# A change to a kernel

A Trainium2 kernel in raw Bass. Each change is traced through the code before it is run; then its result is given, and at the end why.

## The inputs

From the reference program:

~~~python
D_MODEL = 1024
BATCH = 1
SEQ = 512
DEPTH = 2
HEAD_DIM = 64
N_GROUPS = D_MODEL // HEAD_DIM
N_MEM_HEADS = 4
N_MIX_HEADS = N_GROUPS - N_MEM_HEADS
D_MIX = N_MIX_HEADS * HEAD_DIM
D_MEM = N_MEM_HEADS * HEAD_DIM
CHUNK = 128
Q_BLOCK = 128
N_MEM_TOKENS = 256
D_FF = 4 * D_MODEL
N_A_LAYERS = DEPTH - DEPTH // 2
N_B_LAYERS = DEPTH // 2
DN_ALPHA = (2 * DEPTH) ** 0.25
DN_BETA = (8 * DEPTH) ** -0.25
LN_EPS = 1e-5
kernel_name = "yoco_gmlp_fox_memory_hybrid"
_drawn_inputs = setup_inputs
def setup_inputs(seed: int = 0) -> dict:
    key = jax.random.key(seed)
    ks = jax.random.split(key, 20)
    f32 = jnp.float32
    d = D_MODEL
    nrm = lambda k, shp: jax.random.normal(k, shp, f32)
    x = nrm(ks[0], (BATCH, SEQ, d))
    mem = nrm(ks[1], (BATCH, N_MEM_TOKENS, d))
    a_w_in = nrm(ks[2], (N_A_LAYERS, d, 2 * D_MIX + D_MEM)) * d ** -0.5
    a_sgu_ln_g = 1.0 + 0.02 * nrm(ks[3], (N_A_LAYERS, D_MIX))
    a_sgu_ln_b = 0.02 * nrm(ks[4], (N_A_LAYERS, D_MIX))
    a_w_s = nrm(ks[5], (N_A_LAYERS, N_MIX_HEADS, CHUNK, CHUNK)) * (0.5 * CHUNK ** -0.5)
    a_b_s = 1.0 + 0.02 * nrm(ks[6], (N_A_LAYERS, N_MIX_HEADS, CHUNK))
    kv_wk = nrm(ks[7], (d, D_MIX)) * d ** -0.5
    kv_wv = nrm(ks[8], (d, D_MIX)) * d ** -0.5 * DN_BETA
    kv_wf = nrm(ks[9], (d, N_MIX_HEADS)) * d ** -0.5
    kv_w = jnp.concatenate([kv_wk, kv_wv, kv_wf], axis=-1)
    kv_b_f = jnp.linspace(1.0, 6.0, N_MIX_HEADS, dtype=f32) + 0.01 * nrm(ks[10], (N_MIX_HEADS,))
    b_w_q = nrm(ks[11], (N_B_LAYERS, d, D_MIX + D_MEM)) * d ** -0.5
    mk = nrm(ks[12], (DEPTH, d, D_MEM)) * d ** -0.5
    mv = nrm(ks[13], (DEPTH, d, D_MEM)) * d ** -0.5 * DN_BETA
    mem_w_kv = jnp.concatenate([mk, mv], axis=-1)
    w_o = nrm(ks[14], (DEPTH, D_MIX + D_MEM, d)) * (D_MIX + D_MEM) ** -0.5 * DN_BETA
    ln_g = 1.0 + 0.02 * nrm(ks[15], (DEPTH, 2, d))
    ln_b = 0.02 * nrm(ks[16], (DEPTH, 2, d))
    w_up = nrm(ks[17], (DEPTH, d, D_FF)) * d ** -0.5
    w_down = nrm(ks[18], (DEPTH, D_FF, d)) * D_FF ** -0.5 * DN_BETA
    return {"x": x, "mem": mem, "a_w_in": a_w_in, "a_sgu_ln_g": a_sgu_ln_g,
            "a_sgu_ln_b": a_sgu_ln_b, "a_w_s": a_w_s, "a_b_s": a_b_s,
            "kv_w": kv_w, "kv_b_f": kv_b_f, "b_w_q": b_w_q, "mem_w_kv": mem_w_kv,
            "w_o": w_o, "ln_g": ln_g, "ln_b": ln_b, "w_up": w_up, "w_down": w_down}
def setup_inputs(seed=0):
    import zlib
    import numpy as np
    out = dict(_drawn_inputs(seed))
    spreads = {}
    factors = {'mem': 4.469, 'a_sgu_ln_g': 28.711, 'a_sgu_ln_b': 29.714, 'a_b_s': 8.0, 'mem_w_kv': 3.627}
    for name, (base, spread) in spreads.items():
        noise = np.random.default_rng([zlib.crc32(name.encode()), seed]).standard_normal(out[name].shape)
        drawn = base * np.exp(spread * noise) if base else spread * noise
        out[name] = __import__('jax').numpy.asarray(drawn.astype(out[name].dtype))
    for name, factor in factors.items():
        out[name] = (out[name] * factor).astype(out[name].dtype)
    return out
~~~

## The kernel

This version passes the check below. Parts that the changes do not touch are left out, as marked.

~~~python
from contextlib import ExitStack
import concourse.bass as bass
from concourse import mybir
from concourse.alu_op_type import AluOpType as ALU
ACT = mybir.ActivationFunctionType
AX = mybir.AxisListType
F32 = mybir.dt.float32
F32R = mybir.dt.float32r
P = 128
HALF = P // 2
MASKED = -1.0e37
LN_EPS = 1e-5
class Pos:
    def __init__(self, base, trip=None, step=0):
        self.base, self.trip, self.step = base, trip, step
    def at(self, off=0, mul=1):
        n = self.base * mul + off
        return n if self.trip is None else self.trip * (self.step * mul) + n
    def half(self, off=0):
        n = (self.base + off) // 2
        return n if self.trip is None else self.trip * (self.step // 2) + n
    def plus(self, off):
        return Pos(self.base + off, self.trip, self.step)
    def times(self, mul, off=0):
        return Pos(self.base * mul + off, self.trip, self.step * mul)
    @property
    def slot(self):
        return self.base % 2
# ... lines 29 to 31 left out
def trunk_kernel(nc, x, mem, a_w_in, a_sgu_ln_g, a_sgu_ln_b, a_w_s, a_b_s, kv_w, kv_b_f, b_w_q,
                 mem_w_kv, w_o, ln_g, ln_b, norms, w_up, w_down, out):
    _, T, D = out.shape
    M = mem.shape[2]
    KT = D // P
    TT = T // P
    MT = M // P
    HEADS = a_w_s.shape[1]
    PAIRS = HEADS // 2
    DMIX = HEADS * HALF
# ... lines 42 to 46 left out
    assert (T, D, M, HEADS, FF) == (512, 1024, 256, 12, 4096) and a_w_s.shape[2] == P and x.shape == (P, KT, T)
# ... lines 48 to 56 left out
    G_DN = [[48, 72], [132, 156]]
    B_BQ, G_BQ = 94, 84
    B_FOX, G_FOX = 96, 86
    WHOLE = [4, 6, 4]
# ... lines 61 to 70 stand in the diff
    T_MV = 16
    T_STEP = [0, 1]
    OPEN = 6
    WARM = 13
# ... lines 75 to 81 left out
    with ctx:
        def psum(name):
            return ctx.enter_context(nc.psum_tensor(name, [P, 512], F32))
        def sem(name):
            return ctx.enter_context(nc.semaphore(name))
        base = [(nc.sbuf_base + 63) // 64 * 64]
        def put(name, shape, dtype, offset=None):
            size = 4
            for n in shape[1:]:
                size *= n
            if offset is None:
                offset = base[0]
                base[0] += (size + 63) // 64 * 64
            assert offset + size <= nc.sbuf_usable_end, (name, offset + size)
            return nc.alloc_sbuf_tensor_at(name, shape, dtype, offset=offset)
        K1 = 1024
        X0 = base[0]
        x_hi = put("x_hi", [P, KT, T], F32R)
        x_lo = put("x_lo", [P, KT, T], F32R)
# ... lines 101 to 108 left out
        ident = put("ident", [P, P], F32)
# ... lines 110 to 117 left out
        row_sum = put("row_sum", [P, 16], F32)
        inv_sum = put("inv_sum", [P, 16], F32)
        sgu_stats = put("sgu_stats", [P, TT, PAIRS // 2, 6], F32)
        sgu_mv = put("sgu_mv", [P, TT, 2], F32)
# ... lines 122 to 129 stand in the diff
        top = base[0] + (128 - base[0]) % 512
        mix_hi = put("mix_hi", [P, KT, T], F32R, top)
        mix_lo = put("mix_lo", [P, KT, T], F32R, top + 16 * K1)
        qm = put("qm", [P, 2 * MEMPAIRS, T], F32R, top + 32 * K1)
        A0 = top + 40 * K1
# ... lines 135 to 140 left out
        ws_hi = put("ws_hi", [P, HEADS, P], F32R, A0 + 48 * K1)
        ws_lo = put("ws_lo", [P, HEADS, P], F32R, A0 + 54 * K1)
        bs_raw = put("bs_raw", [P, HEADS, P], F32, top)
        bs_rows = put("bs_rows", [P, HEADS, P], F32R, A0 + 60 * K1)
        gate_even = put("gate_even", [P, 2, 2 * P], F32, A0 + 66 * K1)
        g_all = put("g_all", [P, DMIX], F32, top + 16 * K1)
        b_all = put("b_all", [P, DMIX], F32, top + 19 * K1)
        memt_hi = put("memt_hi", [P, KT, M], F32R, top)
        memt_lo = put("memt_lo", [P, KT, M], F32R, top + 8 * K1)
        mem_raw = put("mem_raw", [P, KT, M], F32, top + 16 * K1)
# ... lines 151 to 153 left out
        ws_raw = put("ws_raw", [P, HEADS, P], F32, top + 22 * K1)
# ... lines 155 to 160 left out
        B0 = A0 + 40 * K1
        pb_hi = [put("pb_hi0", [P, TT + 1, T], F32R, B0), put("pb_hi1", [P, TT, TT + 1, P], F32R, B0)]
        pb_lo = [put("pb_lo0", [P, TT + 1, T], F32R, B0 + 10 * K1), put("pb_lo1", [P, TT, TT + 1, P], F32R, B0 + 10 * K1)]
        pm_hi = put("pm_hi", [P, 2, MT, T], F32R, B0)
# ... lines 165 to 170 stand in the diff
        tri_r = put("tri_r", [P, T], F32R, B0 + 26 * K1)
        f_log = put("f_log", [P, TT, HEADS], F32, B0 + 28 * K1)
        f_abs = put("f_abs", [P, TT, HEADS], F32, B0 + 28 * K1 + 192)
        f_neg = put("f_neg", [P, TT, HEADS], F32, B0 + 28 * K1 + 384)
# ... lines 175 to 180 stand in the diff
        h_lo = put("h_lo", [P, FT, T], F32R, top + 32 * K1)
        L0 = top + 64 * K1
        shift = put("shift", [P, T], F32, L0)
# ... lines 184 to 197 left out
        split_at = [[top + 48 * K1, top + 56 * K1], [low, low + 24 * K1 + 512], [top + 48 * K1, top + 56 * K1]]
        split_hi = [put(f"split_hi{n}{c}", [P, KT, P], F32R, split_at[n][c]) for n in range(3) for c in range(2)]
        split_lo = [put(f"split_lo{n}{c}", [P, KT, P], F32R, split_at[n][c] + 4 * K1) for n in range(3) for c in range(2)]
        lead_hi = put("lead_hi", [P, KT, P], F32R, top + 32 * K1)
        lead_lo = put("lead_lo", [P, KT, P], F32R, top + 36 * K1)
# ... lines 203 to 218 left out
        pv = [psum("pv0"), psum("pv1")]
        rows_of = [sc, tr, pv, proj]
        stat = [sc, pv]
        w_landed = [sem("w_landed0"), sem("w_landed1")]
        w_hi_ready, w_split = sem("w_hi_ready"), sem("w_split")
# ... lines 224 to 250 left out
        inv_done, probs_ready = sem("inv_done"), sem("probs_ready")
        pv_done, mix_hi_ready, mix_ready = sem("pv_done"), sem("mix_hi_ready"), sem("mix_ready")
        vt_done, vt_hi, vt_ready = sem("vt_done"), sem("vt_hi"), sem("vt_ready")
# ... lines 254 to 260 stand in the diff
        sq_ready, sum_added, sq_added = sem("sq_ready"), sem("sum_added"), sem("sq_added")
        stat_done, spread_done = sem("stat_done"), sem("spread_done")
        ln_step, ln_root = sem("ln_step"), sem("ln_root")
# ... lines 264 to 275 left out
            slot = Pos(B_DN[1][1] + k).slot
            return [part[:, slot].rearrange("p k n -> p (k n)") for part in (w_hi, w_lo)]
        block = ctx.enter_context(nc.Block())
# ... lines 279 to 290 stand in the diff
        def raw(b):
            if b.trip is None and 2 <= b.base < OPEN:
                return open_raw[:, b.base - 2]
            return w_raw[:, b.slot]
        def landed(b):
            if b.trip is None and b.base < OPEN:
                return open_landed[b.base - 1], 16
            return w_landed[b.slot], b.half(2 - OPEN) * 16
        def space(b):
            if b.trip is None and b.base < OPEN + 2:
                return max(b.base - OPEN + 1, 0)
            if b.trip is None and b.base in SPLIT_UNITS + [B_WO[1] + 1]:
                return 0
            if b.trip is None and b.base in NEXT_UNITS:
                return b.base - 2
            if b.trip is None and b.base in FREED_UNITS:
                return b.base - 5
            if b.trip is None and b.base in EARLY_UNITS:
# ... lines 309 to 328 left out
        def x32_tile(j):
            if j.trip is None:
                return x32[:, j.base, :]
            return x32[:, bass.ds(j.at(), 1), :].rearrange("p a t -> p (a t)")
        def up_bank(g):
            spare = [G_UP[layer][0] + c for layer in range(2) for c in (1, 2)] + [G_WO[layer] + 2 for layer in range(2)]
            return tr[g.slot] if g.trip is None and g.base in spare else proj[g.slot]
# ... lines 336 to 345 left out
        def stacked(s):
            return not double(s) and s.base < 7
# ... lines 348 to 355 left out
        def fox(s):
            return STEP_FOX <= s.base <= STEP_LAST
        def double(s):
            return s.trip is None and s.base == STEP_B
# ... lines 360 to 392 left out
        def _(sp):
            def load(b, source):
                if b.trip is None and b.base < OPEN:
                    sp.dma_start(raw(b), source).then_inc(landed(b)[0], 16)
                    return
                wait(sp, w_split, b.base - OPEN + 1 if b.trip is None and b.base < OPEN + 2 else b.at(-1))
# ... lines 399 to 437 left out
            for c in range(PAIRS):
# ... lines 439 to 442 left out
                elif c == 1:
                    sp.dma_start(g_all[:, :], a_sgu_ln_g.broadcast_to([P, DMIX])).then_inc(sgu_landed, 16)
                    sp.dma_start(b_all[:, :], a_sgu_ln_b.broadcast_to([P, DMIX])).then_inc(sgu_landed, 16)
# ... lines 446 to 452 left out
                elif c == 3:
                    sp.dma_start(wf_raw[:, :, :], kv_w[:, 2 * DMIX:].rearrange("(k p) n -> p k n", p=P)).then_inc(wf_landed, 16)
                    sp.dma_start(bf_row[:, :], kv_b_f.rearrange("(a n) -> a n", a=1).broadcast_to([P, HEADS])).then_inc(wf_landed, 16)
# ... lines 456 to 483 left out
        def _(pe):
            def products(target, terms, start=True, stop=True):
                for n, (lhs, rhs) in enumerate(terms):
                    last = pe.matmul(target, lhs, rhs, start=start and n == 0,
                                     stop=stop and n == len(terms) - 1)
                return last
# ... lines 490 to 535 left out
            def first_projection():
                bank = proj[0][:, 0:M]
                for half in range(2):
                    tiles = range(half * KT // 2, (half + 1) * KT // 2)
                    pe.wait_ge(w_hi_ready if half else first_hi, 1)
# ... lines 541 to 588 left out
            def scores(s, u):
# ... lines 590 to 593 left out
                if fox(s):
                    c = step_kind(s).slot
                    if u == 0:
                        g = step_kind(s).times(3, G_FOX)
                        for q in (g, g.plus(1)):
                            pe.wait_ge(proj_free[q.slot], Pos(q.base, q.trip, q.step).half(2))
# ... lines 600 to 627 left out
            def attend_pair(s, pair):
# ... lines 629 to 631 left out
                for head in range(2):
                    if pair == 0 and head == 1:
                        pe.wait_ge(f_step, 1)
# ... lines 635 to 674 left out
            def pair_step(s, b=None, g=None, values=None, extra=None):
                mixing = b is not None and s.base < STEP_B
                at = [0, 4, 6] if mixing else [0, 0, 4] if s.base == STEP_B else [0, 3, 6]
                at += [8, 11, 14, 16, 18, 19, 21, 24]
                def filler(n):
                    if b is not None:
                        c = at[n] // KT
                        project(b.plus(c), g.plus(c), x_hi, x_lo, parts=(at[n] - c * KT, at[n + 1] - c * KT))
                    elif extra:
                        for part in extra.get(n, ()):
                            out_start(1, *part)
                for u in range(8):
                    filler(u)
                    if ahead(s):
                        scores(s, u)
                    if u >= 2:
                        turn(s, u - 2)
                    if not ahead(s):
                        scores(s, u)
                    if mixing and u in (4, 7):
                        turn_z(3 * s.base + u // 6)
                    if mixing and s.base and u == 1:
                        turn_z(2)
                attend(s, 0)
                turn(s, 6)
                filler(8)
                turn(s, 7)
                if s.base == STEP_B:
                    cumulate()
                filler(9)
                attend(s, 1)
                if values is not None:
                    turn_values(s, values)
# ... lines 708 to 747 left out
            def out_start(layer, c, n):
                def ready(n):
                    if layer:
                        pe.wait_ge(mix_ready, 2 * STEP_B + n + 1 if n < 2 else 2 * (STEP_FOX + n - 2) + 2)
                        if n >= 2 and stacked(Pos(STEP_FOX + n - 2)):
                            pe.wait_ge(small_added, stacked_at(Pos(STEP_FOX + n - 2), 1))
# ... lines 754 to 779 left out
            def shift_sum(n):
                pe.wait_ge(shift_ready, n + 1)
                products(sc[0][:, :], [(ones_r[:, :], shift_in[:, :])]).then_inc(shift_done, 1)
# ... lines 783 to 847 left out
            def feed_forward(layer):
                for half in range(2):
# ... lines 850 to 884 left out
                    with pe.Fori(0, KT // 2 - 1 - half) as i:
# ... lines 886 to 905 left out
            def spatial_gate():
# ... lines 907 to 909 left out
                for j in range(PAIRS):
                    both = slice(2 * j, 2 * j + 2)
                    for c in range(2):
                        wait(pe, sgu_gated, 2 * (j - 1) + c + 1)
                        twice = bs_rows[:, both].rearrange("p (a h) t -> p a (h t)", a=1).broadcast_to([P, 2, 2 * P])
                        products(sc[c][:, :].rearrange("p (a x) -> p a x", a=2), [(ones_r[:, :], twice)], stop=False)
                        pe.wait_ge(z_ready, j + 1)
                        for n in range(2):
                            own = sc[c][:, n * 2 * P:(n + 1) * 2 * P]
                            zh, zl = z_hi[:, j, 2 * c + n], z_lo[:, j, 2 * c + n]
                            last = products(own, [(zh, ws_hi[:, both]), (zh, ws_lo[:, both]), (zl, ws_hi[:, both])], start=False, stop=n == 1)
                        last.then_inc(sgu_done, 1)
                    out_start(0, 0, j)
                    if j >= 2:
                        out_start(0, 1, j - 2)
            def forget_gate():
# ... lines 926 to 938 stand in the diff
                pe.wait_ge(f_step, 5)
                pe.wait_ge(tri_set, 2)
                pe.wait_ge(exp_done, 8 * STEP_B + 7)
                for t in range(TT):
                    span = tri_r[:, 0:T - t * P]
                    last = products(sc[0][:, t * P:T], [(lf_hi[:, t], span), (lf_lo[:, t], span)],
                                    t == 0, t == TT - 1)
                last.then_inc(cum_done, 1)
            pe.wait_ge(const_r, 2)
            for n in range(WARM):
                pe.matmul(pv[1][:, :].rearrange("p (a n) -> p a n", a=TT), ones_r[:, :],
                          ones_r[:, :].rearrange("p (a n) -> p a n", a=1).broadcast_to([P, TT, P]), start=True, stop=True)
# ... lines 951 to 959 left out
            opening_projection(Pos(B_AQ), Pos(G_AQ), x_hi, x_lo, lambda k: pe.wait_ge(x_hi_ready, k + 1), trunk_ready)
            project(Pos(B_AQ + 1), Pos(G_AQ + 1), x_hi, x_lo)
            pe.wait_ge(const_ready, 4)
            pe.wait_ge(mk_copied, 2 * MEMPAIRS)
            for s in range(2):
                pair_step(Pos(STEP_A + s), Pos(B_AV + 3 * s), Pos(G_AV + 3 * s))
            project(Pos(B_AU), Pos(G_AU), x_hi, x_lo, parts=(0, 3))
            turn_z(PAIRS - 1)
            project(Pos(B_AU), Pos(G_AU), x_hi, x_lo, parts=(3, KT))
            project(Pos(B_AU + 1), Pos(G_AU + 1), x_hi, x_lo)
# ... lines 970 to 976 stand in the diff
                memory_projection(1, first, (0, 2))
                layer_sums(n, 1, True)
                memory_projection(1, first, (2, 5))
# ... lines 980 to 987 left out
            project_two(Pos(B_BQ), Pos(G_BQ), 1)
# ... lines 989 to 992 left out
            pair_step(Pos(STEP_B), Pos(B_FOX), Pos(G_FOX), values=Pos(0))
            with pe.Fori(0, 2) as i:
                for j in range(2):
                    pair_step(Pos(STEP_FOX + j, i, 2), Pos(B_FOX + 3 * (j + 1), i, 6),
                              Pos(G_FOX + 3 * (j + 1), i, 6), values=Pos(j + 1, i, 2))
            pair_step(Pos(7), Pos(B_FOX + 15), Pos(G_FOX + 15), values=Pos(5))
            pair_step(Pos(STEP_LAST), extra={0: [(0, 0)], 1: [(0, 1)], 2: [(0, 2)], 3: [(0, 3)], 4: [(1, 0)], 5: [(0, 4)], 6: [(1, 1)],
# ... lines 1000 to 1005 left out
        def _(act):
            def prepare(b):
                if b.trip is None and b.base >= B_DN[1][1] + 2 * KT:
                    return
                act.wait_ge(*landed(b))
                wait(act, w_used, space(b))
                act.copy(weights(b)[0], raw(b)).then_inc(w_hi_ready, 1)
            def prepare_row(k):
                b = Pos(B_DN[1][1] + k)
                act.wait_ge(*landed(b))
                if k < FT - LATE:
                    act.wait_ge(w_used, B_DN[1][1] + k - 1)
                elif k >= FT - LATE // 2:
                    act.wait_ge(w_used, B_DN[1][1] + k - 1 - LATE // 2)
                act.copy(down_parts(k)[0], w_raw[:, b.slot].rearrange("p k n -> p (k n)")).then_inc(w_hi_ready, 1)
# ... lines 1021 to 1052 left out
            def exponentials(s, u):
# ... lines 1054 to 1057 left out
                if double(s):
# ... lines 1059 to 1064 left out
                act.activation(probs[:, u % 2, 0:n], sc[u % 2][:, 0:n], ACT.Exp, bias=neg_max[:, u:u + 1],
                               scale=-1.0 if fox(s) else 1.0, accum_out=row_sum[:, u:u + 1]).then_inc(exp_done, 1)
# ... lines 1067 to 1070 left out
            def attended(s, head):
                rows = slice(head * HALF, (head + 1) * HALF)
                act.wait_ge(pv_done, s.at(head + 1, 2))
                if double(s):
                    for part in range(2):
                        last = act.copy(mix_hi[own_rows(part), PAIRS + head, :], pv[part][own_rows(part), :])
                    last.then_inc(mix_hi_ready, 1)
                    return
                if stacked(s):
                    wait(act, small_added, stacked_at(s, head, -2))
                    act.copy(small[rows, :], pv[head][other_rows(head), :]).then_inc(small_ready, 1)
                act.copy(mix_hi[rows, bass.ds(step_tile(s), 1), :], pv[head][rows, :].rearrange("p (a t) -> p a t", a=1))\
                    .then_inc(mix_hi_ready, 1)
            def step_projection(s, b, g, c):
                if s.base < STEP_B:
                    wait(act, z_turned, g.base - G_AV - 1)
                plain(b, g, v_tmp[:, g.slot, :])
            def cum_rows(pair):
                act.wait_ge(f_step, 6)
# ... lines 1090 to 1094 left out
            def fox_head(b, g, c, head):
                j, rows = (g.base - G_FOX) // 3 % 2, own_rows(head)
                act.wait_ge(w_used, b.at(1))
                act.activation((qs, ks)[c][rows, j, head, :], proj[g.slot][rows, :], ACT.Copy,
                               scale=(SCALE, 1.0)[c]).then_inc((fox_q_hi, fox_k_hi)[c], 1)
            def pair_step(s, b=None, g=None, values=None, early=None, lead=None):
                mixing = b is not None and s.base < STEP_B
                reading = b is not None and s.base >= STEP_B
# ... lines 1103 to 1111 stand in the diff
                    if ahead(s):
                        exponentials(s, u)
                    if u >= 2:
                        turned_probs(s, u - 2)
                    if not ahead(s):
                        exponentials(s, u)
                    if double(s) and u == 0:
                        act.wait_ge(f_step, 4)
                        act.wait_ge(lf_zeroed, 2)
                        for r in range(0, P, 32):
                            last = act.copy(lf_hi[:, :, r:r + HEADS], f_sp[:, :, :])
                        last.then_inc(f_act, 1)
                    if mixing and u in (2, 5):
                        step_projection(s, b.plus(u // 3), g.plus(u // 3), u // 3)
                    if reading and u == 2:
                        for head in range(2):
                            fox_head(b, g, 0, head)
                    if reading and u in (5, 6):
                        fox_head(b.plus(1), g.plus(1), 1, u - 5)
# ... lines 1131 to 1133 left out
                if double(s):
                    act.wait_ge(cum_done, 1)
                    act.copy(cum[:, :], sc[0][:, :]).then_inc(f_act, 1)
                if lead is not None:
                    prepare(lead)
                if early is not None:
# ... lines 1140 to 1146 stand in the diff
                    act.wait_ge(vt_done, values.at(1))
                    act.copy(value_hi(v_cat[:, values.slot]), by_heads(values_bank(s)[:, :])).then_inc(vt_hi, 1)
            def squares(n, j, g):
                if j.base < 2:
# ... lines 1151 to 1167 left out
            def finish(n, h, tiles):
                own, m = tokens(h), 2 * n + h
                for k in tiles:
                    if shared(h, k):
                        act.wait_ge(fin_shared, shared_at(n, k))
                        act.copy(x_hi[:, k, own], x32[:, k, own]).then_inc(x_hi_ready, 1)
                        continue
                    act.wait_ge(fin_moved, KT * m + k + 1)
                    gain = dict(bias=par[:, 32 + KT * n + k:33 + KT * n + k], scale=par[:, KT * n + k:KT * n + k + 1])
                    if k == 0:
                        act.activation(x_hi[:, k, own], x32[:, k, own], ACT.Identity, **gain).then_inc(x_hi_ready, 1)
                        act.wait_ge(x_hi_ready, KT * (m + 1) + k + 1)
                        act.activation(x32[:, k, own], x32[:, k, own], ACT.Identity, **gain).then_inc(fin_ready, 1)
                    else:
                        act.activation(x32[:, k, own], x32[:, k, own], ACT.Identity, **gain).then_inc(fin_ready, 1)
                        act.wait_ge(fin_ready, fin_at(n, h, k))
                        act.copy(x_hi[:, k, own], x32[:, k, own]).then_inc(x_hi_ready, 1)
            def feed_forward(layer):
                for half in range(2):
                    def up(tile):
                        b, g = tile.plus(B_UP[layer][half]), tile.plus(G_UP[layer][half])
                        h = tile.plus((2 * layer + half) * FT)
                        if half or tile.base > 2:
                            prepare(b.plus(1))
# ... lines 1192 to 1199 left out
                    with act.Fori(0, (FT - first) // 2) as i:
# ... lines 1201 to 1203 left out
                    if not half:
                        with act.Fori(0, KT) as i:
# ... lines 1206 to 1219 left out
                    with act.Fori(0, 2) as i:
# ... lines 1221 to 1229 left out
                    finish(n, 0, range(3))
                    part_squares(n, 6, 1)
                    prepare(Pos(B_MEM[1][2]))
                    finish(n, 0, range(3, 6))
                    prepare(Pos(B_MEM[1][3]))
                    part_squares(n, 7, 1)
                    finish(n, 0, range(6, KT))
# ... lines 1237 to 1244 stand in the diff
                prepare(Pos(b + 3))
                shift_source(n, g)
                prepare(Pos(b + 4))
# ... lines 1248 to 1256 left out
                finish(n, 0, range(1))
                part_squares(n, 4, 1)
                finish(n, 0, range(1, 4))
                part_squares(n, 5, 1)
                prepare(Pos(b + 8))
                finish(n, 0, range(4, 5))
                part_squares(n, 6, 1)
                finish(n, 0, range(5, 6))
                prepare(Pos(b + 9))
                part_squares(n, 7, 1)
                finish(n, 0, range(6, KT))
                root(n, 1)
            def trunk_hi(tiles):
                for k in tiles:
                    act.wait_ge(x_landed[k // 2], 16)
                    act.copy(x_hi[:, k], x32[:, k]).then_inc(x_hi_ready, 1)
            for half in range(2):
# ... lines 1274 to 1278 left out
                act.copy(w_hi[:, 0, part], w_raw[:, 0, part]).then_inc(w_hi_ready if half else first_hi, 1)
# ... lines 1280 to 1301 left out
            for c in range(PAIRS):
# ... lines 1303 to 1310 left out
                elif c in (2, 3):
# ... lines 1312 to 1326 left out
            prepare(Pos(LEAD_UNITS[0]))
# ... lines 1328 to 1338 left out
            finish(0, 1, range(KT))
            prepare(Pos(31))
            feed_forward(0)
            for c in range(MEMPAIRS):
                if c:
                    prepare(Pos(B_BQ + c + 1))
                memory_queries(Pos(B_BQ + c), Pos(G_BQ + c), c)
            memory_values()
            prepare(Pos(B_FOX + 1))
            act.wait_ge(tri_set, 1)
            act.copy(tri_r[:, :], tri_f[:, :]).then_inc(tri_set, 1)
            act.wait_ge(f_step, 2)
            act.activation(f_exp[:, :, :], f_abs[:, :, :], ACT.Exp).then_inc(f_act, 1)
# ... lines 1352 to 1361 stand in the diff
            act.dma_start(g_out[:, :], ln_g[1, 1:2, :].broadcast_to([P, D])).then_inc(out_landed, 16)
            act.dma_start(b_out[:, :], ln_b[1, 1:2, :].broadcast_to([P, D])).then_inc(out_landed, 16)
            prepare(Pos(B_UP[1][0] + 2))
            finish(2, 1, range(KT))
# ... lines 1366 to 1373 left out
        def _(dve):
            def rest(target, whole, hi):
                return dve.tensor_tensor(target, whole, hi.bitcast(F32), ALU.subtract)
            def prepare(b):
                if b.trip is None and b.base >= B_DN[1][1] + 2 * KT:
                    return
                dve.wait_ge(w_hi_ready, b.at(1))
                hi, lo = weights(b)
                rest(lo, raw(b), hi).then_inc(w_split, 1)
            def prepare_row(k):
                b = Pos(B_DN[1][1] + k)
                hi, lo = down_parts(k)
                dve.wait_ge(w_hi_ready, b.at(1))
# ... lines 1387 to 1463 left out
            def add_small(s, head):
                rows = slice(head * HALF, (head + 1) * HALF)
                own = mix_lo[rows, step_tile(s), :]
                dve.wait_ge(small_ready, stacked_at(s, head))
                dve.wait_ge(mix_ready, s.at(head + 1, 2))
                dve.tensor_tensor(own, own.bitcast(F32), small[rows, :], ALU.add).then_inc(small_added, 1)
            def natural_z(n):
                dve.wait_ge(z_turned, n + 1)
                dve.tensor_copy(z_nat[:, :, n * P:(n + 1) * P], pv[Z_BANK[n]][:, :].rearrange("p (t c) -> p t c", t=TT)).then_inc(z_out, 1)
# ... lines 1473 to 1487 left out
            def gate_norm(n):
                dve.wait_ge(bn_step, TT + 1)
                dve.wait_ge(zn_ready, n + 1)
                dve.scalar_tensor_tensor(out=z_nat[:, n], in0=z_nat[:, n], scalar=sgu_rstd[:, n:n + 1], in1=b_all[:, :],
                                         op0=ALU.mult, op1=ALU.add).then_inc(zg_ready, 1)
# ... lines 1493 to 1505 left out
            def cum_rows(pair):
                dve.wait_ge(f_step, 6)
# ... lines 1508 to 1512 left out
            def pair_step(s, b=None, g=None, values=None, early=None, lead=None):
                mixing = b is not None and s.base < STEP_B
                reading = b is not None and s.base >= STEP_B
                if ahead(s):
                    row_max(s, 0)
                for u in range(8):
                    if not ahead(s):
                        row_max(s, u)
                    if mixing and u in (0, 3, 6):
# ... lines 1522 to 1528 stand in the diff
                        dve.wait_ge(f_act, 2)
                        dve.tensor_tensor(f_sp[:, :, :], f_ln[:, :, :], f_neg[:, :, :], ALU.add).then_inc(f_step, 1)
                    if double(s) and u == 1:
                        dve.wait_ge(f_step, 4)
                        dve.wait_ge(lf_zeroed, 2)
                        dve.wait_ge(f_act, 3)
                        for r in range(0, P, 32):
                            last = rest(lf_lo[:, :, r:r + HEADS], f_sp[:, :, :], lf_hi[:, :, r:r + HEADS])
                        last.then_inc(f_step, 1)
                    if ahead(s):
                        if u + 1 < 8:
                            row_max(s, u + 1)
                        normalize(s, u)
                    if u >= 2:
# ... lines 1543 to 1550 stand in the diff
                        natural_z(2)
                    if reading and u in (2, 3):
                        fox_query(values, g, u - 2)
                    if reading and u == 6:
                        fox_key(values, g.plus(1), 0)
# ... lines 1556 to 1560 left out
                if reading:
                    prepare(b.plus(3))
                    fox_key(values, g.plus(1), 1)
                if double(s):
                    dve.wait_ge(f_act, 4)
                    for r in (32, 96):
                        last = rest(cum[r:r + 32, :], sc[0][r:r + 32, :], cum[r:r + 32, :])
# ... lines 1568 to 1575 stand in the diff
                    rest(value_lo(v_cat[:, values.slot]), by_heads(values_bank(s)[:, :]),
                         value_hi(v_cat[:, values.slot])).then_inc(vt_ready, 1)
            def residual(n, b, g, j, first=True, target=None):
                tile = x32_tile(j)
                dve.wait_ge(w_used, b.at(1))
                dve.scalar_tensor_tensor(out=tile if target is None else target, in0=tile, scalar=ALPHA if first else 1.0, in1=up_bank(g)[:, :],
                                         op0=ALU.mult, op1=ALU.add).then_inc(proj_free[g.slot], 1)
# ... lines 1583 to 1586 left out
            def shifted_residual(n, b, g, j):
# ... lines 1588 to 1591 left out
                dve.tensor_tensor(tile, tile, proj[g.slot][:, :], ALU.add).then_inc(proj_free[g.slot], 1)
            def pre_shift(j):
                dve.tensor_tensor(x32[:, j], x32[:, j], shift[:, :], ALU.subtract).then_inc(pre_shifted, 1)
            def part_residual(n, b, j, h):
# ... lines 1596 to 1602 left out
                if n % 2:
                    dve.tensor_tensor(x32[:, j, own], x32[:, j, own], proj[g.slot][:, 0:HT], ALU.add).then_inc(proj_free[g.slot], 1)
                else:
                    dve.scalar_tensor_tensor(out=x32[:, j, own], in0=x32[:, j, own], scalar=ALPHA, in1=proj[g.slot][:, 0:HT],
                                             op0=ALU.mult, op1=ALU.add).then_inc(proj_free[g.slot], 1)
# ... lines 1608 to 1611 left out
            def add_last(n):
                own, g = tokens(0), part_g(n, 0, KT - 1)
                dve.wait_ge(proj_free[g.slot], g.half(2))
                for source, adds, sums in ((x32[:, KT - 1, own], sum_added, total), (square[:, 1, own], sq_added, total_sq)):
# ... lines 1616 to 1618 left out
                    dve.tensor_tensor(sums[:, own], sums[:, own], source, ALU.add).then_inc(adds, 1)
# ... lines 1620 to 1635 left out
            def finish(n, h, between={}):
                m, own = 2 * n + h, tokens(h)
                def move(k):
                    dve.wait_ge(spread_done, 2 * m + 2)
                    dve.wait_ge(fin_scaled, KT * m + k + 1)
                    dve.tensor_tensor(x32[:, k, own], x32[:, k, own], stat[h][1][:, 0:HT], ALU.subtract).then_inc(fin_moved, 1)
                def affine(k):
                    dve.wait_ge(par_landed, 16)
                    dve.wait_ge(fin_moved, KT * m + k + 1)
                    dve.tensor_scalar(x32[:, k, own], x32[:, k, own], par[:, KT * n + k:KT * n + k + 1],
                                      par[:, 32 + KT * n + k:33 + KT * n + k], ALU.mult, ALU.add).then_inc(fin_shared, 1)
                def scale(k):
                    dve.tensor_tensor(x32[:, k, own], x32[:, k, own], stat[h][0][:, 0:HT], ALU.mult).then_inc(fin_scaled, 1)
                dve.wait_ge(spread_done, 2 * m + 1)
                for k in range(KT):
                    if not shared(h, k - 1):
                        scale(k)
                    if k != 1 and not shared(h, k - 1):
                        move(max(k - 1, 0))
                    if shared(h, k):
                        move(k)
                        scale(k + 1)
                        affine(k)
                    for other in between.get(k, ()):
                        other()
                move(KT - 1)
            def trunk_tail(n):
                own = tokens(1)
                for k in TAIL:
                    dve.wait_ge(x_hi_ready, KT * (2 * n + 2) + k + 1)
                    rest(x_lo[:, k, own], x32[:, k, own], x_hi[:, k, own]).then_inc(x_tail, 1)
            def feed_forward(layer):
                for half in range(2):
                    def up(tile):
# ... lines 1670 to 1674 left out
                        raw, here = h_raw[:, tile.slot:tile.slot + 1, :], bass.ds(tile.at(), 1)
                        wide = relu[:, tile.slot:tile.slot + 1, :]
                        dve.tensor_tensor(raw, wide, wide, ALU.mult).then_inc(relu_sq, 1)
                        dve.wait_ge(relu_sq, h.at(1))
                        dve.wait_ge(h_hi_ready, h.at(1))
                        rest(h_lo[:, here, :], raw, h_hi[:, here, :]).then_inc(h_ready, 1)
# ... lines 1681 to 1683 left out
                    with dve.Fori(0, (FT - first) // 2) as i:
# ... lines 1685 to 1687 left out
                    if not half:
                        with dve.Fori(0, KT // 2) as i:
# ... lines 1690 to 1704 left out
                    with dve.Fori(0, KT // 2 - 2) as i:
# ... lines 1706 to 1717 left out
                    finish(n, 0, {3: (lambda: part_residual(n, b + 13, 6, 1),)})
                    prepare(Pos(B_MEM[1][2]))
                    prepare(Pos(B_MEM[1][3]))
# ... lines 1721 to 1727 stand in the diff
                for j in range(2):
                    residual(n, Pos(b + j), Pos(g + j), Pos(j))
                for j in range(2):
# ... lines 1731 to 1744 left out
                finish(n, 0, {0: (lambda: part_residual(n, b + 4, 4, 1),), 4: (lambda: part_residual(n, b + 5, 5, 1),)})
# ... lines 1746 to 1755 left out
            for half in range(2):
                part = slice(half * KT // 2, (half + 1) * KT // 2)
                dve.wait_ge(w_hi_ready if half else first_hi, 1)
# ... lines 1759 to 1766 left out
            def trunk_rest(k):
                dve.wait_ge(x_hi_ready, k + 1)
                rest(x_lo[:, k], x32[:, k], x_hi[:, k]).then_inc(x_rest, 1)
# ... lines 1770 to 1837 left out
            prepare(Pos(LEAD_UNITS[0]))
# ... lines 1839 to 1842 left out
            finish(0, 1, {0: (lambda: memory_keys(1, 1),)})
# ... lines 1844 to 1846 left out
            feed_forward(0)
            for c in range(MEMPAIRS):
                if c:
# ... lines 1850 to 1860 stand in the diff
            dve.tensor_scalar(f_neg[:, :, :], f_log[:, :, :], -1.0, 0.0, ALU.mult, ALU.max).then_inc(f_step, 1)
            pair_step(Pos(STEP_B), Pos(B_FOX), Pos(G_FOX), values=Pos(0))
            for j in range(4):
                pair_step(Pos(STEP_FOX + j), Pos(B_FOX + 3 * (j + 1)), Pos(G_FOX + 3 * (j + 1)), values=Pos(j + 1))
            pair_step(Pos(7), Pos(B_FOX + 15), Pos(G_FOX + 15), values=Pos(5), early=Pos(B_WO[1] + 1))
            pair_step(Pos(STEP_LAST), lead=Pos(LEAD_UNITS[1]))
            out_projection(1)
            finish(2, 1)
# ... lines 1869 to 1873 left out
            for t in range(TT):
# ... lines 1875 to 1887 left out
                for c, part in enumerate(halves_of):
                    dve.wait_ge(y_centred, 2 * t + c + 1)
                    dve.scalar_tensor_tensor(out=y_nat[:, t, part], in0=y_nat[:, t, part], scalar=y_rstd[:, t:t + 1],
                                             in1=b_out[:, part], op0=ALU.mult, op1=ALU.add).then_inc(y_done, 1)
        @block.gpsimd
        def _(pool):
# ... lines 1894 to 1898 left out
            def trunk_lo(m, k, own=slice(0, T)):
# ... lines 1900 to 1906 left out
                pool.tensor_tensor(x_lo[:, k, own], x32[:, k, own], x_hi[:, k, own].bitcast(F32), ALU.subtract).then_inc(x_ready, 1)
# ... lines 1908 to 1930 left out
            pool.affine_select(out=ws_raw[:, :, :], in_=ws_raw[:, :, :], compare_op=ALU.is_ge, fill=0.0, base=0,
                               pattern=[[0, HEADS], [1, P]], channel_multiplier=-1).then_inc(ws_masked, 1)
# ... lines 1933 to 1940 left out
            pool.tensor_copy(wf_hi[:, :, :], wf_raw[:, :, :]).then_inc(wf_hi_ready, 1)
            pool.wait_ge(wf_hi_ready, 1)
            pool.tensor_tensor(wf_lo[:, :, :], wf_raw[:, :, :], wf_hi[:, :, :].bitcast(F32), ALU.subtract).then_inc(wf_ready, 1)
# ... lines 1944 to 1948 left out
            def add_tile(n, j, g):
                first = j.base == 1
                tile_there(n, j, g)
                for source, adds, sums, other in ((x32_tile(j), sum_added, total, x32[:, 0]),
# ... lines 1953 to 1957 left out
                    pool.tensor_tensor(sums[:, :], other if first else sums[:, :], source, ALU.add).then_inc(adds, 1)
            def add_part(n, j, h):
                g, own = part_g(n, h, j), tokens(h)
                pool.wait_ge(proj_free[g.slot], g.half(2))
                for source, adds, sums in ((x32[:, j, own], sum_added, total), (square[:, j % 2, own], sq_added, total_sq)):
# ... lines 1963 to 1965 left out
                    pool.tensor_tensor(sums[:, own], sums[:, own], source, ALU.add).then_inc(adds, 1)
            def layer_norm(n):
# ... lines 1968 to 1982 left out
                if n == 1:
                    for part in (lf_hi, lf_lo):
                        pool.memset(part[:, :, :].bitcast(F32), 0.0).then_inc(lf_zeroed, 1)
# ... lines 1986 to 1988 left out
                    pool.wait_ge(lf_zeroed, 2)
# ... lines 1990 to 2011 left out
def kernel(**inputs):
# ... lines 2013 to 2017 left out
    def units(w):
# ... lines 2019 to 2035 left out
~~~

## The check

Each version is built for the chip and then run in the instruction-level simulator with its race detector on. The run must end, and the outputs must be finite and agree with the reference within bounds. A version can fail by a data race, a semaphore race, a deadlock, NaN or inf, wrong values, a read of memory that it has not written, or a refusal by the build. The simulator fills memory that was never written with NaN and refuses most reads of bytes that still belong to an earlier tile. The race detector takes semaphore waits and drains, with what follows from them, as order. Queue order serves between TensorE's matmuls and transposes, except in the row-tile case below; on another engine it does not order a compute instruction's write after an earlier compute instruction's read, whatever the distance. It also counts as data races, when nothing orders them, two engines on one PSUM bank and 32-partition quadrant, reads included; two matmuls from different row tiles of one tiling mode into one bank and quadrant; and two Pool instructions in which different Q7 cores both read or both write the same 16 partitions, the cores being counted from each operand's start partition. A wait on an engine's compute instruction covers its earlier compute instructions. Most reads of SBUF or PSUM bytes last written under another tensor's name are refused, padding included.

## Change 1, to the kernel above

~~~diff
--- before.py
+++ after.py
@@ -61,10 +61,11 @@
     G_LN = [G_WO[0], G_DN[0][1], G_WO[1]]
     SPLIT_UNITS = [24, 25, 90, 91, 120, 121]
     AHEAD_UNITS = [28, 29, 94, None, 124, 125]
+    QUERY_UNITS = [None, None, None, None, None, 95]
     LEAD_UNITS = [20, 116]
     NEXT_UNITS = [23, 119]
     FREED_UNITS = [27, 123]
-    EARLY_UNITS = LEAD_UNITS + [22, 117, 118, 26, 27, 28, 29, 30, 31, 92, 93, 94, 122, 123, 124, 125]
+    EARLY_UNITS = LEAD_UNITS + [22, 117, 118, 26, 27, 28, 29, 30, 31, 92, 93, 94, 95, 122, 123, 124, 125]
     PART0, SQ0, ADD0 = [0, 4, 6], [0, 12, 22], [0, 10, 18]
     HT = T // 2
     STEP_A, STEP_B, STEP_FOX, STEP_LAST = 0, 2, 3, 8
@@ -122,8 +123,8 @@
         sgu_root = put("sgu_root", [P, TT], F32)
         sgu_rstd = put("sgu_rstd", [P, TT], F32)
         wf_raw = put("wf_raw", [P, KT, HEADS], F32)
-        wf_hi = put("wf_hi", [P, KT, HEADS], F32R)
-        wf_lo = put("wf_lo", [P, KT, HEADS], F32R)
+        wf_both = put("wf_both", [P, KT, 2 * HEADS], F32R)
+        wf_hi, wf_lo = wf_both[:, :, 0:HEADS], wf_both[:, :, HEADS:2 * HEADS]
         bf_row = put("bf_row", [P, HEADS], F32)
         v_tmp = put("v_tmp", [P, 2, T], F32)
         probs = put("probs", [P, 2, T], F32)
@@ -165,6 +166,8 @@
         pm_lo = put("pm_lo", [P, 2, MT, T], F32R, B0 + 10 * K1)
         pn_hi = put("pn_hi", [P, 2, MT, T], F32R, top)
         pn_lo = put("pn_lo", [P, 2, MT, T], F32R, top + 16 * K1)
+        third_hi = put("third_hi", [P, KT, P], F32R, top + 8 * K1)
+        third_lo = put("third_lo", [P, KT, P], F32R, top + 24 * K1)
         cum = put("cum", [P, T], F32R, B0 + 20 * K1)
         lf_hi = put("lf_hi", [P, TT, P], F32R, B0 + 22 * K1)
         lf_lo = put("lf_lo", [P, TT, P], F32R, B0 + 24 * K1)
@@ -175,6 +178,7 @@
         f_exp = put("f_exp", [P, TT, HEADS], F32, B0 + 28 * K1 + 576)
         f_ln = put("f_ln", [P, TT, HEADS], F32, B0 + 28 * K1 + 768)
         f_sp = put("f_sp", [P, TT, HEADS], F32, B0 + 28 * K1 + 960)
+        f_part = put("f_part", [P, TT, HEADS], F32, B0 + 28 * K1 + 1152)
         f_turned = put("f_turned", [P, T], F32, A0 + 4 * K1)
         tri_f = put("tri_f", [P, T], F32, A0 + 6 * K1)
         h_hi = put("h_hi", [P, FT, T], F32R, top)
@@ -254,7 +258,7 @@
         row_ready = sem("row_ready")
         wf_hi_ready, wf_ready = sem("wf_hi_ready"), sem("wf_ready")
         q_copied, lf_ones, tri_set = sem("q_copied"), sem("lf_ones"), sem("tri_set")
-        f_done, f_out, lf_zeroed, f_step, f_act, cum_done = sem("f_done"), sem("f_out"), sem("lf_zeroed"), sem("f_step"), sem("f_act"), sem("cum_done")
+        f_added, f_done, f_out, lf_zeroed, f_step, f_act, cum_done = sem("f_added"), sem("f_done"), sem("f_out"), sem("lf_zeroed"), sem("f_step"), sem("f_act"), sem("cum_done")
         relu_sq, h_hi_ready, h_ready = sem("relu_sq"), sem("h_hi_ready"), sem("h_ready")
         shift_ready, shift_done, shifted = sem("shift_ready"), sem("shift_done"), sem("shifted")
         shift_out, pre_shifted = sem("shift_out"), sem("pre_shifted")
@@ -279,12 +283,14 @@
         def weights(b):
             if b.trip is None and 2 <= b.base < OPEN:
                 return open_hi[:, b.base - 2], open_lo[:, b.base - 2]
-            for units in (SPLIT_UNITS, AHEAD_UNITS):
+            for units in (SPLIT_UNITS, AHEAD_UNITS, QUERY_UNITS):
                 if b.trip is None and b.base in units:
                     n = units.index(b.base)
                     return split_hi[n][:, :, :], split_lo[n][:, :, :]
             if b.trip is None and b.base == B_WO[1] + 1:
                 return second_hi[:, :, :], second_lo[:, :, :]
+            if b.trip is None and b.base == B_FOX + 2:
+                return third_hi[:, :, :], third_lo[:, :, :]
             if b.trip is None and b.base in LEAD_UNITS + NEXT_UNITS:
                 return lead_hi[:, :, :], lead_lo[:, :, :]
             return w_hi[:, b.slot], w_lo[:, b.slot]
@@ -926,13 +932,13 @@
                 pe.wait_ge(wf_ready, 1)
                 terms = []
                 for k in range(KT):
-                    terms += [(wf_hi[:, k], x_hi[:, k]), (wf_hi[:, k], x_lo[:, k]), (wf_lo[:, k], x_hi[:, k])]
-                products(pv[1][0:HEADS, :], terms).then_inc(f_done, 1)
+                    terms += [(wf_both[:, k], x_hi[:, k]), (wf_both[:, k], x_lo[:, k])]
+                products(pv[1][0:2 * HEADS, :], terms).then_inc(f_done, 1)
             def turn_forget_gate():
                 pe.wait_ge(f_out, 1)
                 for t in range(TT):
-                    last = pe.transpose(pv[1][:, t * HEADS:(t + 1) * HEADS], f_turned[0:HEADS, t * P:(t + 1) * P],
-                                        ident[0:HEADS, 0:HEADS])
+                    last = pe.transpose(pv[1][:, t * 2 * HEADS:(t + 1) * 2 * HEADS], f_turned[0:2 * HEADS, t * P:(t + 1) * P],
+                                        ident[0:2 * HEADS, 0:2 * HEADS])
                 last.then_inc(f_done, 1)
             def cumulate():
                 pe.wait_ge(f_act, 3)
@@ -970,7 +976,7 @@
             for n in range(2, PAIRS):
                 project(Pos(B_AU + n), Pos(G_AU + n), x_hi, x_lo)
             spatial_gate()
-            for c, n in ((0, 6), (1, 4), (1, 5), (0, 7), (1, 6), (1, 7)):
+            for c, n in ((1, 4), (1, 5), (0, 6), (1, 6), (0, 7), (1, 7)):
                 out_start(0, c, n)
             out_projection(0)
             def memory_pair(first, n):
@@ -1103,9 +1109,10 @@
                 for u in range(8):
                     if mixing and u in (0, 3, 6):
                         prepare(b.plus(u // 3 + 1))
-                    if reading and u == (3 if double(s) else 4):
+                    if reading and u == 4 and not double(s):
                         prepare(b.plus(2))
                     if reading and u == 7:
+                        act.wait_ge(w_hi_ready, b.at(3))
                         prepare(b.plus(3))
                     if fox(s) and reading and u == 0:
                         prepare(b.plus(1))
@@ -1140,7 +1147,7 @@
                     prepare(early)
                 if b is not None:
                     step_projection(s, b.plus(2), g.plus(2), 2)
-                if early is not None:
+                if fox(s) and values is not None:
                     cum_rows(values)
                 attended(s, 1)
                 if values is not None:
@@ -1237,8 +1244,8 @@
                     root(n, 1)
                     memory_projection(1, 2)
                     prepare(Pos(B_BQ))
+                    prepare(Pos(B_BQ + 1))
                     memory_projection(1, 3)
-                    prepare(Pos(B_BQ + 1))
                     finish(n, 1, range(KT))
             def out_projection(layer):
                 b, g, n = B_WO[layer], G_WO[layer], 2 * layer
@@ -1352,10 +1359,8 @@
             act.wait_ge(f_act, 1)
             act.activation(f_ln[:, :, :], f_exp[:, :, :], ACT.Ln, bias=1.0).then_inc(f_act, 1)
             pair_step(Pos(STEP_B), Pos(B_FOX), Pos(G_FOX), values=Pos(0))
-            with act.Fori(0, 2) as i:
-                for j in range(2):
-                    pair_step(Pos(STEP_FOX + j, i, 2), Pos(B_FOX + 3 * (j + 1), i, 6),
-                              Pos(G_FOX + 3 * (j + 1), i, 6), values=Pos(j + 1, i, 2))
+            for j in range(4):
+                pair_step(Pos(STEP_FOX + j), Pos(B_FOX + 3 * (j + 1)), Pos(G_FOX + 3 * (j + 1)), values=Pos(j + 1))
             pair_step(Pos(7), Pos(B_FOX + 15), Pos(G_FOX + 15), values=Pos(5), early=Pos(B_WO[1] + 1))
             pair_step(Pos(STEP_LAST), lead=Pos(LEAD_UNITS[1]))
             out_projection(1)
@@ -1522,7 +1527,11 @@
                         prepare(b.plus(u // 3 + 1))
                     if reading and u == 0:
                         prepare(b.plus(1))
-                    if reading and u == (3 if double(s) else 4):
+                    if double(s) and u == 0:
+                        third = b.plus(2)
+                        dve.wait_ge(*landed(third))
+                        dve.tensor_copy(weights(third)[0], raw(third)).then_inc(w_hi_ready, 1)
+                    if reading and u == (0 if double(s) else 4):
                         prepare(b.plus(2))
                     if double(s) and u == 0:
                         dve.wait_ge(f_step, 3)
@@ -1543,8 +1552,10 @@
                         turned_probs(s, u - 2)
                     if not ahead(s):
                         normalize(s, u)
-                    if u in (1, 2) and s.base in (STEP_A + 1, STEP_FOX + 1, STEP_FOX + 2, STEP_FOX + 3, STEP_FOX + 4):
+                    if u in (1, 2) and s.base == STEP_A + 1:
                         add_small(s.plus(-1), u - 1)
+                    if u == 1 and fox(s) and s.base > STEP_FOX:
+                        add_small(s.plus(-1), 1)
                     if mixing and u in (4, 7):
                         natural_z(3 * s.base + u // 6)
                     if mixing and s.base and u == 1:
@@ -1568,8 +1579,10 @@
                     last.then_inc(f_step, 1)
                 if early is not None:
                     prepare(early)
-                elif s.base >= STEP_B and values is not None:
+                if double(s):
                     cum_rows(values)
+                elif fox(s) and stacked(s):
+                    add_small(s, 0)
                 attended(s, 1)
                 if values is not None:
                     dve.wait_ge(vt_hi, values.at(1))
@@ -1721,7 +1734,7 @@
                     part_residual(n, b + 15, 7, 1)
                     moments(n, 1)
                     prepare(Pos(B_BQ))
-                    finish(n, 1, {2: (lambda: prepare(Pos(B_BQ + 1)),)})
+                    finish(n, 1, {1: (lambda: prepare(Pos(B_BQ + 1)),)})
                     trunk_tail(n)
             def out_projection(layer):
                 b, g, n = B_WO[layer], G_WO[layer], 2 * layer
@@ -1850,11 +1863,14 @@
                     prepare(Pos(B_BQ + c + 1))
                 memory_queries(Pos(G_BQ + c), Pos(Q_BQ + c), c)
             dve.wait_ge(f_done, 1)
-            dve.tensor_copy(f_turned[0:HEADS, :], pv[1][0:HEADS, :]).then_inc(f_out, 1)
+            dve.tensor_copy(f_turned[0:2 * HEADS, :], pv[1][0:2 * HEADS, :]).then_inc(f_out, 1)
             memory_values()
             dve.wait_ge(f_done, 2)
-            dve.tensor_tensor(f_log[:, :, :], pv[1][:, 0:TT * HEADS].rearrange("p (t h) -> p t h", t=TT),
-                              bf_row[:, :].rearrange("p (a h) -> p a h", a=1).broadcast_to([P, TT, HEADS]), ALU.add).then_inc(f_step, 1)
+            f_both = pv[1][:, 0:TT * 2 * HEADS].rearrange("p (t h) -> p t h", t=TT)
+            dve.tensor_tensor(f_part[:, :, :], f_both[:, :, HEADS:2 * HEADS],
+                              bf_row[:, :].rearrange("p (a h) -> p a h", a=1).broadcast_to([P, TT, HEADS]), ALU.add).then_inc(f_added, 1)
+            dve.wait_ge(f_added, 1)
+            dve.tensor_tensor(f_log[:, :, :], f_both[:, :, 0:HEADS], f_part[:, :, :], ALU.add).then_inc(f_step, 1)
             dve.wait_ge(f_step, 1)
             dve.scalar_tensor_tensor(out=f_abs[:, :, :], in0=f_log[:, :, :], scalar=-1.0, in1=f_log[:, :, :],
                                      op0=ALU.mult, op1=ALU.min).then_inc(f_step, 1)
~~~

### Trace

1. Hunks in order.
 - `QUERY_UNITS` puts unit 95 at index 5, and `EARLY_UNITS` gains 95.
 - `wf_hi` and `wf_lo` become slices of `wf_both`, 24 columns.
 - `third_hi` and `third_lo` are new at top+8K and top+24K. `f_part` is new at B0+28K+1152.
 - `f_added` is a new semaphore. `weights` gets two new cases, for units 95 and 98.
 - The forget gate and its transpose use 24 rows of `pv[1]`.
 - The PE's `out_start` order changes after `spatial_gate`.
 - ACT drops prepare(98) in the double step, waits on `w_hi_ready` before b+3, and runs `cum_rows` in all fox steps with values. Its step loop is unrolled, and prepare(95) moves earlier.
 - DVE does the hi copy of unit 98 at u = 0, then its split. The `add_small` calls are re-placed, `cum_rows` stays only in the double step, and prepare(95) moves to k = 1.
 - DVE forms `f_log` in two adds.

2. Gate weights. `wf_both` takes 8*24*4 = 768 bytes, the same as two times 384. Pool writes columns 0:12 and 12:24 before `wf_ready`. The stationary operand is [128, 24] and the output is `pv[1][0:24]`, one column tile. The terms give hi·x in rows 0:12 and lo·x in rows 12:24. DVE copies 24 rows to `f_turned`, and four transposes place 24 columns each, 96 in all. `f_both` splits them as 4 by 24. This adds only the lo·lo product, so the value is sound.

3. The two adds. Each has one PSUM input and one SBUF input, which is legal for VectorE (it may take one tensor input from PSUM). Does `f_log` read `f_part` too early? `dve.wait_ge(f_added, 1)` separates them. `f_part` is 192 bytes, from 1152 to 1344 past B0+28K, right behind `f_sp` (960 to 1152). Closed on the printed layout.

4. Unit 98 in the double step, b = 96. DVE at u = 0 runs prepare(97), which waits `w_hi_ready` >= 98, an ACT increment. Then it waits for landed(98), `w_landed[0]` >= 47*16. The load of 98 needs `w_split` >= 97, given by the split of unit 96 in the c = 1 trip of the query loop. DVE then raises `w_hi_ready` to 99, and prepare(98) waits for 99.
 - Could ACT's unit 99 increment come first and satisfy that wait wrongly? `act.wait_ge(w_hi_ready, b.at(3))` = 99 precedes prepare(99), so the order is fixed.

5. The `third` bytes. top+8K..12K and top+24K..28K are mix tiles 4 and 5 of hi and lo. `pn_hi` ends at top+8K and `pn_lo` at top+24K, so neither touches them. The double step writes mix tiles 6 and 7 (`PAIRS + head`). Assuming that step 3+n writes tile n, tile 4 is first written in step 7, behind `pv_done` and so behind the PE's reads of unit 98. Earlier `h_hi` readers ended before `part_residual(n, b + 15, 7, 1)`, which lies earlier in DVE's queue. No clash is visible.

6. Unit 95 goes to `split_hi21`/`split_lo21`, at top+56K and top+60K, inside `h_lo`. ACT reaches the copy after `root(n, 1)`, which needs the sums of all tiles and so every down product. DVE reaches it after `part_residual` of the last unit. The branch of `space` that handles 95 is left out. Nothing printed shows a fault.

7. `add_small`. Its printed body has no guard:
 `dve.wait_ge(small_ready, stacked_at(s, head))`, then the wait on `mix_ready`, then the add and `small_added`.
 The producer is ACT's `attended`: `if stacked(s):` ... `.then_inc(small_ready, 1)`. `stacked` is `not double(s) and s.base < 7`. So steps 0, 1, 3, 4, 5 and 6 produce two increments each, 12 in all.

8. The old consumer set was steps 1 and 4, 5, 6, 7 (`STEP_FOX + 1` to `STEP_FOX + 4`), for previous steps 0, 3, 4, 5, 6. Step 1's own call must stand in left-out lines or in the double step's. The new conditions, by hand:
 - Step 1: u = 1, 2 give add_small(0, 0) and add_small(0, 1), unchanged.
 - Step 3: `s.base > STEP_FOX` is false; the tail gives add_small(3, 0), since `stacked(3)` holds. ACT's attended(3, 0) stands before its attended(3, 1) and needs only an older `small_added`, so no cycle.
 - Step 4: u = 1 gives add_small(3, 1); the tail gives add_small(4, 0).
 - Step 7: u = 1 gives add_small(6, 1); at the tail step 7 is unstacked, so no add_small.
 - Step 8: u = 1, `fox(s)` is `STEP_FOX <= s.base <= STEP_LAST`, which is true for 8, and 8 > 3. This gives add_small(Pos(7), 1).

9. Is that last call harmless? Step 7 is not stacked, so ACT gives no `small_ready` for it. `stacked_at` is left out. It must count two per stacked step for the existing uses to work: step 6, head 1 is the 12th increment. The natural continuation for step 7, head 1 is 14, while the semaphore ends at 12. No other printed line raises `small_ready`. ACT's step 8 is unstacked as well. DVE therefore stops at u = 1 of step 8, before its later `normalize` calls. The PE then lacks probabilities, and ACT waits on the PE.
 - If `stacked_at` saturated at 12, the wait would pass and stale `small` would be added again to `mix_lo` tile 4, giving wrong values instead.

10. Other places. `cum_rows` now runs on DVE for the double step and on ACT for steps 3 to 7, so each `values` is served once. The PE `out_start` reorder keeps all six pairs, with n rising within each c. ACT's unrolling keeps the same positions.

11. Weighing. The gate, unit 98 and unit 95 changes hold on the printed lines. The call add_small(Pos(7), 1) is reached on every schedule and waits for an increment that step 7 does not make. The forecast is a hang in the last pair step; wrong values come second, only if the unseen count saturates.

Verdict before the run: it deadlocks (chance of passing: 5 in 100).

### Result

The version deadlocked.

~~~text
DeadlockException: Deadlock detected!
simulate(): machine quiescent with 8 timeline(s) still parked — deadlock:
  The program has branches, so an instruction said to be still to come may never run.
  Core 0: DVE is stuck at I-8731 (EventSemaphore, just before kernel.py:1474): small_ready (Sem203) is 12 and must be >= 14. Everything found on this core that adds to it has run; ACT I-6709 (TensorCopy, kernel.py:1087) is the last in program order.
  Core 0: ACT is stuck at I-6787 (Activation, kernel.py:1071): max_done (Sem164) is 67 and must be >= 68. DVE I-9806 (ISA, kernel.py:1432) would add 1, but comes 3 instructions after I-8731, where DVE is stuck; 4 more instructions would add to it.
  Core 0: SP is stuck at I-9676 (FusedRegOps, just before kernel.py:405): w_split (Sem103) is 116 and must be >= 117. DVE I-8786 (TensorTensor, kernel.py:1381) would add 1, but comes 33 instructions after I-8731, where DVE is stuck; 35 more instructions would add to it.
  Core 0: PE is stuck at I-4056 (EventSemaphore, just before kernel.py:536): probs_ready (Sem167) is 66 and must be >= 67. DVE I-8738 (TensorScalarPtr, kernel.py:1450) would add 1, but comes 5 instructions after I-8731, where DVE is stuck; 5 more instructions would add to it.
  Core 0: PL is stuck at I-9542 (EventSemaphore, just before kernel.py:1974): shifted (Sem192) is 4 and must be >= 5. DVE I-8801 (TensorTensor, kernel.py:1599) would add 1, but comes 41 instructions after I-8731, where DVE is stuck; 1 more inst
~~~

## Trying a fix

Steps 8 and 9 of the trace found this fault. DVE I-8731 is the wait of `add_small(Pos(7), 1)`: `small_ready` stands at 12 and 14 is asked. ACT I-6709 is the last producer, from step 6; the ACT, PE, SP and PL stops follow from DVE's.

~~~diff
--- before.py
+++ after.py
@@ -1555,5 +1555,5 @@
                     if u in (1, 2) and s.base == STEP_A + 1:
                         add_small(s.plus(-1), u - 1)
-                    if u == 1 and fox(s) and s.base > STEP_FOX:
+                    if u == 1 and fox(s) and s.base > STEP_FOX and stacked(s.plus(-1)):
                         add_small(s.plus(-1), 1)
                     if mixing and u in (4, 7):
~~~

For step 8, `stacked(Pos(7))` is false, so the unmatched call goes. Steps 4 to 7 keep theirs, and with the tail calls the consumers again number 12, as the producers do. No space or other count changes. The risk is a fault that the hang hid in the last step or after it, or a race report on unit 95, unit 98 or `cum_rows`, whose guards are partly left out. It weighs less than the plain match of the message. Chance of passing: 83 in 100.

The patched version passed the check.

The run confirms that step 8's extra call was the only fault the check met; the patched version was not run on a chip. The patch cures it and gives up neither an overlap nor a part of the change. The forecast's "the consumers again number 12" is not shown: the printed calls number 10, two for step 0 and eight for steps 3 to 6. The two for step 1 are a guess at left-out lines.

## Why change 1 failed

The deciding rule is in the code: a wait needs as many increments as it names, and `stacked` sets them with `s.base < 7`. Before the change the list of steps ended at `STEP_FOX + 4`, step 7, so no call was made for step 7's own output. A chip would hang as well: the Trainium skill's page on debugging hangs names unsatisfiable semaphore waits as a cause.

The trace in hindsight. The forecast was right, and steps 8 and 9 decided it. One detail of step 9 is false: it has ACT waiting on the PE, while the message shows ACT waiting on `max_done`, which a later DVE instruction raises. A detail of step 1 is false as well: only the gate's product uses 24 rows of `pv[1]`, while the transposes read 24 rows of `f_turned` and write 96 columns of `pv[1]` on all its partitions; the verdict does not rest on it. The awaited count rested on the left-out `stacked_at`, a guess that the message settles, and the saturation alternative falls away. Step 5 assumed that step 3+n writes mix tile n, and step 6 left the `space` branch for unit 95 open; the patched version keeps both changes and passes the check, so neither made a fault in the simulator, though the assumption itself stays unseen. Step 8 placed step 1's own call in left-out lines or in the double step's; this stays unseen too, for the message's two counts are of `small_ready`, which those calls await and do not raise.

To carry over. When a list of loop steps that guards a consumer is rewritten as a range or predicate, evaluate it at every step that reaches it, the last included, and compare the calls, one by one, with the producer's own condition and increment count.
